# Software-pipelining of the seven-product FFN units: weight-block preparation split into parts and interleaved under chained PE, DVE and ACT order

A Trainium2 kernel in Tile, reviewed for correctness before it was run.

## The reference

~~~python
import jax, jax.numpy as jnp
from jax import lax
import numpy as np
D_MODEL = 1024
BATCH = 1
SEQ = 512
DEPTH = 2
CHUNK = 64
N_MIXERS = 2
N_SB_LAYERS = (DEPTH + 1) // 2
N_TM_LAYERS = DEPTH // 2
SB_HEADS = 16
SB_HEAD_DIM = D_MODEL // SB_HEADS
SB_QBLOCK = 128
TM_CHUNK = 128
TM_GROUPS = 8
TM_GROUP_DIM = D_MODEL // TM_GROUPS
D_FF = -(-8 * D_MODEL // (3 * 256)) * 256
EPS = 1e-6
kernel_name = "hybrid_stickbreak_tokenmlp_swiglu"
def rms_norm(x, g):
    xf = x.astype(jnp.float32)
    y = xf * lax.rsqrt(jnp.mean(xf * xf, axis=-1, keepdims=True) + EPS)
    return (y * g.astype(jnp.float32)).astype(x.dtype)
def layer_norm(x, g):
    xf = x.astype(jnp.float32)
    mu = jnp.mean(xf, axis=-1, keepdims=True)
    xc = xf - mu
    y = xc * lax.rsqrt(jnp.mean(xc * xc, axis=-1, keepdims=True) + EPS)
    return (y * g.astype(jnp.float32)).astype(x.dtype)
def ada_modulation(c, w, b):
    m = jax.nn.silu(c) @ w + b
    shift, scale, gate = jnp.split(m, 3, axis=-1)
    return shift[:, None, :], scale[:, None, :], gate[:, None, :]
def stick_breaking_attention(q, k, v):
    S = q.shape[2]
    scale = SB_HEAD_DIM ** -0.5
    outs = []
    for qb in range(S // SB_QBLOCK):
        q0 = qb * SB_QBLOCK
        kend = q0 + SB_QBLOCK
        z = jnp.einsum('bhtd,bhsd->bhts', q[:, :, q0:kend], k[:, :, :kend]).astype(jnp.float32) * scale
        t_idx = q0 + jnp.arange(SB_QBLOCK)[:, None]
        s_idx = jnp.arange(kend)[None, :]
        before = s_idx < t_idx
        log_beta = jax.nn.log_sigmoid(z)
        log_1m = jnp.where(before, jax.nn.log_sigmoid(-z), 0.0)
        later = lax.cumsum(log_1m, axis=3, reverse=True) - log_1m
        a = jnp.where(before, jnp.exp(log_beta + later), 0.0)
        outs.append(jnp.einsum('bhts,bhsd->bhtd', a.astype(v.dtype), v[:, :, :kend]))
    return jnp.concatenate(outs, axis=2)
def stick_breaking_mixer(h, w_qkv, w_o):
    B, S, D = h.shape
    qkv = (h @ w_qkv).reshape(B, S, 3, SB_HEADS, SB_HEAD_DIM)
    q = qkv[:, :, 0].transpose(0, 2, 1, 3)
    k = qkv[:, :, 1].transpose(0, 2, 1, 3)
    v = qkv[:, :, 2].transpose(0, 2, 1, 3)
    o = stick_breaking_attention(q, k, v)
    return o.transpose(0, 2, 1, 3).reshape(B, S, D) @ w_o
def token_mixing_mixer(h, w_in, ln_g, w_s, b_s, w_out):
    B, S, D = h.shape
    uv = jax.nn.gelu(h @ w_in)
    u, v = jnp.split(uv, 2, axis=-1)
    v = layer_norm(v, ln_g)
    n = S // TM_CHUNK
    v = v.reshape(B, n, TM_CHUNK, TM_GROUPS, TM_GROUP_DIM)
    pos = jnp.arange(TM_CHUNK)
    chunk_causal = (pos[:, None] // CHUNK) >= (pos[None, :] // CHUNK)
    ws = jnp.where(chunk_causal[None], w_s, 0.0).astype(v.dtype)
    sv = jnp.einsum('gts,bnsgc->bntgc', ws, v) + b_s.T[None, None, :, :, None]
    y = u * sv.reshape(B, S, D)
    return y @ w_out
def swiglu(h, w_gate, w_up, w_down):
    return (jax.nn.silu(h @ w_gate) * (h @ w_up)) @ w_down
def setup_inputs(seed: int = 0) -> dict:
    key = jax.random.key(seed)
    ks = jax.random.split(key, 24)
    D = D_MODEL
    def nrm(k, shape, s):
        return jax.random.normal(k, shape, jnp.float32) * s
    return {
        "x": nrm(ks[0], (BATCH, SEQ, D), 1.0),
        "c": nrm(ks[1], (BATCH, D), 1.0),
        "mix_ada_w": nrm(ks[2], (DEPTH, D, 3 * D), 0.5 * D ** -0.5),
        "mix_ada_b": nrm(ks[3], (DEPTH, 3 * D), 0.02),
        "mix_pre_g": 1.0 + nrm(ks[4], (DEPTH, D), 0.02),
        "mix_post_g": 1.0 + nrm(ks[5], (DEPTH, D), 0.02),
        "sb_w_qkv": nrm(ks[6], (N_SB_LAYERS, D, 3 * D), D ** -0.5),
        "sb_w_o": nrm(ks[7], (N_SB_LAYERS, D, D), D ** -0.5),
        "tm_w_in": nrm(ks[8], (N_TM_LAYERS, D, 2 * D), D ** -0.5),
        "tm_ln_g": 1.0 + nrm(ks[9], (N_TM_LAYERS, D), 0.02),
        "tm_w_s": nrm(ks[10], (N_TM_LAYERS, TM_GROUPS, TM_CHUNK, TM_CHUNK), TM_CHUNK ** -0.5),
        "tm_b_s": 1.0 + nrm(ks[11], (N_TM_LAYERS, TM_GROUPS, TM_CHUNK), 0.02),
        "tm_w_out": nrm(ks[12], (N_TM_LAYERS, D, D), D ** -0.5),
        "ffn_ada_w": nrm(ks[13], (DEPTH, D, 3 * D), 0.5 * D ** -0.5),
        "ffn_ada_b": nrm(ks[14], (DEPTH, 3 * D), 0.02),
        "ffn_pre_g": 1.0 + nrm(ks[15], (DEPTH, D), 0.02),
        "ffn_post_g": 1.0 + nrm(ks[16], (DEPTH, D), 0.02),
        "ffn_w_gate": nrm(ks[17], (DEPTH, D, D_FF), D ** -0.5),
        "ffn_w_up": nrm(ks[18], (DEPTH, D, D_FF), D ** -0.5),
        "ffn_w_down": nrm(ks[19], (DEPTH, D_FF, D), D_FF ** -0.5),
    }
def reference(x, c, mix_ada_w, mix_ada_b, mix_pre_g, mix_post_g, sb_w_qkv, sb_w_o,
              tm_w_in, tm_ln_g, tm_w_s, tm_b_s, tm_w_out, ffn_ada_w, ffn_ada_b,
              ffn_pre_g, ffn_post_g, ffn_w_gate, ffn_w_up, ffn_w_down):
    for i in range(DEPTH):
        shift, scale, gate = ada_modulation(c, mix_ada_w[i], mix_ada_b[i])
        h = rms_norm(x, mix_pre_g[i]) * (1.0 + scale) + shift
        j = i // N_MIXERS
        if i % N_MIXERS == 0:
            y = stick_breaking_mixer(h, sb_w_qkv[j], sb_w_o[j])
        else:
            y = token_mixing_mixer(h, tm_w_in[j], tm_ln_g[j], tm_w_s[j], tm_b_s[j], tm_w_out[j])
        x = x + gate * rms_norm(y, mix_post_g[i])
        shift, scale, gate = ada_modulation(c, ffn_ada_w[i], ffn_ada_b[i])
        h = rms_norm(x, ffn_pre_g[i]) * (1.0 + scale) + shift
        y = swiglu(h, ffn_w_gate[i], ffn_w_up[i], ffn_w_down[i])
        x = x + gate * rms_norm(y, ffn_post_g[i])
    return x
_drawn_inputs = setup_inputs
def setup_inputs(seed=0):
    import zlib
    import numpy as np
    out = dict(_drawn_inputs(seed))
    spreads = {}
    factors = {'mix_pre_g': 5.84,
     'mix_post_g': 6.536,
     'tm_ln_g': 59.49,
     'tm_b_s': 52.241,
     'ffn_pre_g': 5.039,
     'ffn_post_g': 22.288}
    for name, (base, spread) in spreads.items():
        noise = np.random.default_rng([zlib.crc32(name.encode()), seed]).standard_normal(out[name].shape)
        drawn = base * np.exp(spread * noise) if base else spread * noise
        out[name] = __import__('jax').numpy.asarray(drawn.astype(out[name].dtype))
    for name, factor in factors.items():
        out[name] = (out[name] * factor).astype(out[name].dtype)
    return out
~~~

## The kernel before

This version passed the check below.

Parts that the change does not touch are left out, as marked.

~~~python
from contextlib import ExitStack
import numpy as np
import concourse.bass as bass
import concourse.tile as tile
from concourse import mybir
from concourse._compat import with_exitstack
F32 = mybir.dt.float32
F32R = mybir.dt.float32r
AF = mybir.ActivationFunctionType
ALU = mybir.AluOpType
P = 128
T = 512
NT = T // P
D = 1024
KD = D // P
DFF = 2816
KF = DFF // P
NPAIR = 8
EPS = 1e-6
@with_exitstack
def trunk(ctx: ExitStack, tc: tile.TileContext, A: dict, out: bass.AP):
    nc = tc.nc
    consts = ctx.enter_context(tc.tile_pool(name="consts", bufs=1))
    wraw = ctx.enter_context(tc.tile_pool(name="wraw", bufs=2))
    wpool = ctx.enter_context(tc.tile_pool(name="wpool", bufs=5))
    adas = ctx.enter_context(tc.tile_pool(name="adas", bufs=1))
    npool = ctx.enter_context(tc.tile_pool(name="npool", bufs=2))
    small = ctx.enter_context(tc.tile_pool(name="small", bufs=4))
    s4 = ctx.enter_context(tc.tile_pool(name="s4", bufs=28))
    dram = ctx.enter_context(tc.tile_pool(name="dram", bufs=1, space=bass.MemoryType.DRAM))
    psum = ctx.enter_context(tc.tile_pool(name="psum", bufs=1, space=bass.MemoryType.PSUM))
    uid = [0]
    last_sqrt = [None]
    last_act = [None]
    def nm(s):
        uid[0] += 1
        return f"{s}_{uid[0]}"
    def slot(dt, name, a=2, b=512):
        return s4.tile([P, a, b], dt, tag="s4", name=nm(name))
    def bank(name, tag="b"):
        return psum.tile([P, 512], F32, tag=tag, bufs=6 if tag == "b" else 2, name=nm(name))
    pe = {"prev": None, "chain": False}
    class Written:
        def __init__(self, engine):
            self.engine, self.prev, self.chain, self.gate = engine, None, False, None
        def __getattr__(self, name):
            f = getattr(self.engine, name)
            def call(*a, **k):
                b = f(*a, **k)
                if self.chain and self.prev is not None:
                    order(b, self.prev)
                if self.gate is not None:
                    order(b, self.gate)
                self.prev = b
                return b
            return call
    dve, act = Written(nc.vector), Written(nc.scalar)
    def pe_op(b):
        if pe["chain"] and pe["prev"] is not None:
            order(b, pe["prev"])
        pe["prev"] = b
    def order(b, before):
        tc.add_manual_dep(
            b.ins, before.ins.name,
            mybir.DependencyInfo(mybir.DependencyClass.NoSync, mybir.DependencyReason.DATA),
            reason="order",
        )
    def mm(o, l, r, start, stop, after=None):
        b = nc.tensor.matmul(o, l, r, start=start, stop=stop, skip_group_check=True)
        pe_op(b)
        if after is not None:
            order(b, after)
    last_tp = [None]
    def transpose(o, i):
        last_tp[0] = nc.tensor.transpose(o, i, ident)
        pe_op(last_tp[0])
    def mm3(o, lh, ll, rh, rl, start, stop):
        mm(o, lh, rh, start, False)
        mm(o, lh, rl, False, False)
        mm(o, ll, rh, False, stop)
    def load(dst, src, queue=nc.sync):
        queue.dma_start(out=dst, in_=src)
    def split(hi, lo, src, hi_dve=False):
        if hi_dve:
            dve.tensor_copy(hi, src)
        else:
            act.activation(hi, src, AF.Copy)
        dve.tensor_tensor(lo, src, hi.bitcast(F32), ALU.subtract)
    stream = []
    got = []
    turn = [-1]
    wpools = [(wpool, 5)]
    fwork = {}
    raws = []
    def wload():
        src, a, b, key = stream[len(raws)]
        if src is None:
            raws.append(block_loads(key[1]))
            return
        raw = wraw.tile([P, a, b], F32, tag="raw", name=nm("raw"))
        load(raw[:], src)
        raws.append(raw)
    def wemit():
        n = len(got)
        src, a, b, key = stream[n]
        if len(raws) == n:
            wload()
        if src is None:
            if len(raws) == n + 1 < len(stream) and stream[n + 1][0] is None:
                wload()
            got.append(blocks(*raws[n]))
            return
        raw = raws[n]
        if dve.chain and len(raws) == n + 1 and stream[n + 1][0] is not None:
            wload()
        h, l = wtile(a, b, PLACE(key))
        split(h[:], l[:], raw[:])
        got.append((h, l))
    def placed(pool, first, at, a, b, tag):
        t = pool.tile([P, a * b + LINE], F32R, tag=tag, name=nm(tag))
        o = (first + at) % LINE
        return t[:, o : o + a * b].rearrange("p (a b) -> p a b", a=a)
    def wtile(a, b, at):
        turn[0] = (turn[0] + 1) % sum(c for _, c in wpools)
        pool, first = (wpools[0][0], 8) if turn[0] < wpools[0][1] else (wpools[1][0], 0)
        return tuple(
            placed(pool, first, p, a, b, tag) for tag, p in (("wh", at), ("wl", at + LOW[at]))
        )
    def block_loads(idx):
        x = wraw.tile([P, KD, P], F32, tag="raw", name=nm("rawx"))
        y = fwork["raw"].tile([P, KD, P], F32, tag="raw2", name=nm("rawy"))
        load(x[:], A["wx"][idx])
        load(y[:], A["wy"][idx])
        return x, y
    def blocks(xr, yr):
        fp = fwork["pool"]
        x = wtile(KD, P, NARROW)
        split(x[0][:], x[1][:], xr[:])
        b21 = [placed(fp, 0, NARROW + i * LOW[NARROW], 4, P, f"b21{i}") for i in range(2)]
        split(b21[0][:], b21[1][:], yr[:, 0:4, :])
        f13 = fp.tile([P, KD, P], F32, tag="f13", name=nm("f13"))
        add = dve.tensor_tensor(
            f13[:].rearrange("p (a k) f -> p a (k f)", a=2),
            xr[:].rearrange("p (a k) f -> p a (k f)", a=2),
            yr[:, 4:8, :].rearrange("p (a k) f -> p a (k f)", a=1).to_broadcast([P, 2, 512]),
            ALU.add,
        )
        order(add, ready[0])
        t13 = wtile(KD, P, NARROW)
        split(t13[0][:], t13[1][:], f13[:])
        f24 = fp.tile([P, KD, P], F32, tag="f24", bufs=1, name=nm("f24"))
        dve.tensor_tensor(f24[:, 0:4, :], f13[:, 0:4, :], xr[:, 4:8, :], ALU.add)
        dve.tensor_tensor(f24[:, 4:8, :], f24[:, 0:4, :], yr[:, 0:4, :], ALU.add)
        t24 = wtile(KD, P, NARROW)
        split(t24[0][:], t24[1][:], f24[:])
        def half(t, i):
            return lambda k: (t[0][:, 4 * i + k, :], t[1][:, 4 * i + k, :])
        return {
            "B11": half(x, 0), "B22": half(x, 1), "B21": half(b21, 0),
            "T1": half(t13, 0), "T3": half(t13, 1), "T2": half(t24, 0), "T4": half(t24, 1),
        }
    taken = [0]
    def wget(src, look=3):
        n = taken[0]
        taken[0] += 1
        while len(got) < min(n + 1 + look, len(stream)):
            wemit()
        assert stream[n][3] == src, (stream[n][3], src)
        return got[n]
    def wadd(key, a, b, *idx):
        ap = A[key]
        stream.append((ap[idx], a, b, (key,) + idx))
    NH = 3
    NU = 5
    LAST = (
        [("o", 0), ("o", 1), ("s", 2), ("o", 3), ("s", 4), ("o", 5), ("s", 6), ("o", 7), ("s", 8),
         ("o", 9), ("o", 10)],
        [("m", 2), ("o", 0), ("x", 2), ("s", 4), ("o", 1), ("s", 6), ("s", 5), ("s", 8), ("s", 7),
         ("o", 3), ("o", 9), ("o", 10)],
    )
    NLAST = 3
    LINE = 64
    WIDE, NARROW, MOVING = 0, 16, 48
    LOW = {WIDE: 0, NARROW: 32, MOVING: 32}
    HALVES = [("half", h, j) for h in range(2) for kind, j in LAST[h] if kind != "o"]
    def PLACE(key):
        return NARROW if key[0] in ("wgu", "win_u") else MOVING if key in HALVES else WIDE
    wadd("wv", 2, 512, 0, 0)
    wadd("wqk", 8, P, 0, 0)
    wadd("wv", 2, 512, 0, 1)
    wadd("wqk", 8, P, 0, 1)
    for j in range(2, 4):
        wadd("wv", 2, 512, 0, j)
# ... lines 194 to 200 left out
    for l in range(2):
        for f in range(NH):
            wadd("wgu", 8, P, l, f, 0)
            wadd("wgu", 8, P, l, f, 1)
        for f in range(NH, KF):
            stream.append((None, 0, 0, ("blocks", (l, f - NH))))
        if l == 0:
            for f in range(KF):
                wadd("wdown", 1, D, l, f)
        else:
            for half, items in enumerate(LAST):
                for kind, j in items:
                    if kind != "x":
                        stream.append((
                            A["wdown"][l, 2 * j : 2 * j + 2, :, 0, half * 512 : (half + 1) * 512]
                            .rearrange("f p c -> p f c"), 2, 512, ("half", half, j),
                        ))
        if l == 0:
# ... lines 219 to 227 left out
    st0 = tc.tile_pool(name="st0", bufs=1)
    stp = st0.__enter__()
    def ada0_raw(k):
        raw = stp.tile([P, 2, D + 2], F32, tag="ra", bufs=4, name=nm("ada0"))
# ... lines 232 to 237 left out
    pack = consts.tile([P, KD + P + 2 * KD], F32, name="pack")
    load(pack[:], A["pack"])
    cT, ident = pack[:, :KD], pack[:, KD : KD + P]
    cols = pack[:, KD + P :].rearrange("p (a b) -> p a b", a=2)
    x0 = [slot(F32, "x0", 1, 1024)[:, 0, :] for _ in range(NT)]
    for tt, xt in enumerate(x0):
        load(xt, A["x"][tt * P : (tt + 1) * P, :])
    ra = {0: ada0_raw(0)}
    wload()
    ra[1] = ada0_raw(1)
    wload()
    ra[2] = ada0_raw(2)
    raws.append(stp.tile([P, 2, 512], F32, name="rawv"))
    load(raws[2][:], stream[2][0])
    ra[3] = ada0_raw(3)
    ones_r = consts.tile([P, P], F32R, name="ones")[:]
    scr = stp.tile([P, D + 2], F32, name="scr")
    nc.gpsimd.memset(scr[:, D:], 1.0)
    pe["chain"] = dve.chain = act.chain = True
    epsb = consts.tile([P, 1], F32, name="epsb")
    dve.memset(epsb[:], EPS)
    sc = consts.tile([P, KD], F32, name="sc")
    act.activation(sc[:], cT, AF.Silu)
    act.preload_act_table_set("sqrt_and_others")
    lng = cols[:, 1, :]
    def ada_stt(acc, w, kk):
        dve.scalar_tensor_tensor(
            acc, w, sc[:, kk : kk + 1], acc, ALU.mult, ALU.add
        )
    ada = {}
    class Bg:
        def __init__(self, *parts, slots=False, queue=nc.sync):
            self.slots = slots
            self.queue = queue
            self.bank = lambda: bank("adaps", "p")
            self.parts = [
                (n, int(s), int(s) + (n != "G"), {"G": 2, "A": 1, "B": 0}[n]) for n, s in parts
            ]
            self.gen = self.run()
            self.todo = [(s, part, k) for _, _, s, part in self.parts for k in range(KD)]
            self.raws = []
        def ahead(self, n):
            while len(self.raws) < n:
                raw = fwork["raw"].tile([P, D], F32, tag="raw2", name=nm("rawada"))[:]
                load(raw, A["ada"][self.todo.pop(0)], self.queue)
                self.raws.append(raw)
        def run(self):
            for name, at, s, part in self.parts:
                acc = slot(F32, name, 1, D)[:, 0, :]
                ada[name, at] = acc
                nc.gpsimd.memset(acc, 0.0)
                load(acc[0:1, :], A["adab"][s, part], self.queue)
                for k in range(KD):
                    if self.slots:
# ... lines 292 to 300 left out
            for name, at, s, part in self.parts:
# ... lines 302 to 306 left out
                for b in range(2):
                    c = slice(b * 512, (b + 1) * 512)
                    h = adas.tile([P, 512], F32R, tag="acch", name=nm("acch"))
                    l = adas.tile([P, 512], F32R, tag="accl", name=nm("accl"))
# ... lines 311 to 320 left out
                    else:
                        dve.tensor_tensor(acc[:, c], ps[:], g[:, c], ALU.mult)
        def step(self, n=1):
            while n and next(self.gen, self) is not self:
                n -= 1
            return n
    def rms(part, first=None):
        bias = epsb
        if first is not None:
            bias = small.tile([P, 1], F32, tag="ss", name=nm("ss"))
            dve.tensor_scalar(bias[:], first, 1.0 / D, EPS, ALU.mult, ALU.add)
        sd = small.tile([P, 1], F32, tag="sd", name=nm("sd"))
        last_sqrt[0] = act.activation(sd[:], part, AF.Sqrt, bias=bias[:], scale=1.0 / D)
        r = small.tile([P, 1], F32, tag="r", name=nm("r"))
        return sd, r
    def new_hT():
        return [
            (slot(F32R, "hTh"), slot(F32R, "hTl")) for _ in range(KD // 2)
        ]
    def hTk(hT, k, lo, n):
        h, l = hT[k // 2]
        return h[:, k % 2, lo : lo + n], l[:, k % 2, lo : lo + n]
    def hB(hT, k, lo, n):
        h, l = hT[lo // 256, k // 4]
        lo %= 256
        return h[:, k % 4, lo : lo + n], l[:, k % 4, lo : lo + n]
    def unread():
        return fwork["pool"].tile([P, D], F32, tag="f24", bufs=1, name=nm("junk"))
    def boundary(s, tt, y, xin, hT, S, tag):
        junk = unread()
        halves = [slice(0, 512), slice(512, D)]
        sq = [small.tile([P, 1], F32, tag=f"sq{hf}", name=nm("sq")) for hf in range(2)]
        t = npool.tile([P, D], F32, tag="n", name=nm("t"))
# ... lines 354 to 366 left out
        xd[tt] = dram.tile([P, D], F32, tag=f"x{tt}", bufs=2, name=nm("xd"))
        nc.gpsimd.dma_start(out=xd[tt][:], in_=x)
        sx = small.tile([P, 1], F32, tag="sx", name=nm("sx"))
# ... lines 370 to 395 left out
    def sums(S, tt, a):
# ... lines 397 to 402 left out
        f, g = [npool.tile([P, 2, 4, P], F32, tag="n", name=nm("fs")) for _ in range(2)]
        c0, c1 = [S["c", q][:, :, c] for q in range(2)]
        def part(n, f):
            split(S[n][0][:, :, c], S[n][1][:, :, c], f)
        dve.tensor_tensor(f[:, 0], c0, a[0], ALU.subtract)
# ... lines 408 to 420 left out
    def out_proj(s, nk, get_act, wkey, J, bg, hT, nxt=(), pre=None, S=None, steps=0, bg2=None):
# ... lines 422 to 424 left out
        y = [[None, None] for _ in range(NT)]
        def step(k, tt, a, w, halves=(0, 1)):
            for hf in halves:
                if k == 0 or k == mid and tt == last:
# ... lines 429 to 495 left out
    def square0(tt, engine):
        junk = npool.tile([P, D], F32, tag="n", name=nm("junk"))
        sx = small.tile([P, 1], F32, tag="sx", name=nm("sx"))
# ... lines 499 to 504 left out
        return sx
    def norm0(tt, sd, r1):
        dve.reciprocal(r1[:], sd[:])
        dve.tensor_scalar(x0[tt], x0[tt], r1[:, 0:1], None, ALU.mult)
# ... lines 509 to 525 left out
    V = [[slot(F32, "V") for _ in range(2)] for _ in range(2)]
    def v_step(vb, hf, k, w):
        for part in range(2):
            v_part(vb, k, w, part)
    def v_part(vb, k, w, part, es=None):
        for es in [es] if es else [range(2 - part)]:
            for tt in range(NT):
# ... lines 533 to 541 left out
    def ada_row(k, i):
        if i == 0:
            ab[k] = small.tile([P, 2], F32, tag="ab", name=nm("ab"))
# ... lines 545 to 647 left out
    cc = stp.tile([P, P], F32, name="cc")
# ... lines 649 to 652 left out
    fwork["raw"] = ctx.enter_context(tc.tile_pool(name="wraw2", bufs=2))
    v_evac(vb, 0)
    o8 = []
    with tc.tile_pool(name="att", bufs=1) as att, tc.tile_pool(name="att2", bufs=6) as att2:
        qk = {}
        own = [slice(0, 64), slice(64, P)]
        qlow = att.tile([P, 2, 2, T], F32R, name="qlow")
# ... lines 660 to 708 left out
        NEARLY = 4
        FIRST = (4, 4, 6)
        FILLS = ((2, 3, 2, 3, 2, 3, 1),) * 5 + (
            (2, 2, 2, 2, 2, 2, 0), (4, 2, 1, 1, 0, 0, 0), (3, 0, 2, 0, 2, 1, 0),
        )
        SUMS = ((1, 0, 1, 0, 1, 0, 0),) * 4 + ((1, 1, 1, 0, 1, 0, 0), (1, 1, 1, 0, 0, 0, 1)) + ((1, 1, 1, 1, 1, 1, 0), (1, 0, 1, 0, 1, 1, 0))
# ... lines 715 to 718 left out
        tri = att.tile([P, T + P], F32, name="tri")
# ... lines 720 to 722 left out
        minus = att.tile([P, 1], F32, name="minus")
        nc.gpsimd.memset(minus[:], -1.0)
        def v_next(hf):
            after = [npool.tile([P, 2, 512], F32, tag="n", name=nm("after")) for _ in range(2)]
# ... lines 727 to 735 left out
        def attend(i):
# ... lines 737 to 745 left out
            def scores(js):
                q, kt = qk[i]
                offs, N = layout(js)
                for h in range(2):
                    for j in js:
                        o, n = offs[j], T - P * j
                        js_ = slice(j * P, (j + 1) * P)
                        mm(
                            zb[h][:, o : o + n], q[:, h, js_], kt[:, h, j * P : T],
                            j == js[0], False,
                        )
                        mm(
                            zb[h][:, o : o + n], qlow[:, i % 2, h, js_], kt[:, h, j * P : T],
                            False, True,
                        )
                wide = js[0] != 2
                g = att.tile(
                    [P, 2, N], F32, tag=f"ga{wide}",
                    bufs=3 if wide else 1, name=nm("ga"),
                )
                with tc.issue_after(table.ins):
                    for h in range(2):
                        last_act[0] = act.activation(g[:, h, :N], zb[h][:, :N], AF.Sigmoid, scale=-1.0)
                m = 0 if len(js) == 2 else P
                for h in range(2):
                    dve.tensor_tensor_scan(
                        g[:, h, :], g[:, h, :], tri[:, m : m + N], 1.0, ALU.mult, ALU.max,
                    )
                for j in js:
                    weights[j] = (g, offs[j])
            turned = {}
            def flip(blocks, h):
                ps = tw[h]
                n = 0
                for jj, js in blocks:
                    for j in js:
                        g, o = weights[j]
# ... lines 783 to 785 left out
                ar = att2.tile([P, T], F32, tag="ar", name=nm("ar"))
                act.activation(ar[:, :n], ps[:, :n], AF.Identity, bias=minus[:])
                turned[blocks, h] = ar
            def values():
                for blocks in (LATE, *EARLY):
                    n = 0
                    for jj, js in blocks:
                        w = len(js) * P
                        for h in range(2):
                            mm(
                                av[own[h], js[0] * P : js[0] * P + w],
                                V[vhf][jj // 2][:, jj % 2, vc][:, own[h]],
                                turned[blocks, h][:, n : n + w],
                                blocks is LATE and n == 0, blocks is EARLY[1] and jj == 3,
                            )
                        n += w
            def finish():
                o = slot(F32R, "o")
                o8.append(o)
                split(o[:, 0, :], o[:, 1, :], av[:])
            return scores, flip, values, finish
        pe["chain"] = True
        evac_q(0, pq0)
        evac_k(0, pk0)
        B31, B2, B0 = (3, 1), (2,), (0,)
        LATE = ((2, (2,)), (3, (2, 3)))
        EARLY = ((0, (0,)), (1, (0, 1))), ((2, (0, 1)), (3, (0, 1)))
        step_v = v_next(0)
        vb = [bank("v1") for _ in range(NT)]
        zb = [bank("z") for _ in range(2)]
        bg.bank = None
        cur = attend(0)
        for k in range(KD):
            if k % 2 == 0:
                wv = wget(("wv", 1, k // 2))
            v_step(vb, 1, k, wv)
            if k in (1, 4):
# ... lines 823 to 825 left out
            if k < 4:
                bg.step(1)
        v_evac(vb, 1)
        tw = [bank("tw") for _ in range(2)]
        av = bank("av")
        spare = bank("spare")
        bg.bank = lambda: spare
        dve.chain = act.chain = True
        fill(6)
        cur[0](B0)
        for n in FIRST:
            fill(n)
        for i in range(NPAIR):
            scores, flip, values, finish = cur
            more = i + 1 < NPAIR
            if more:
                cur = attend(i + 1)
            F = iter(zip(FILLS[i], SUMS[i]))
            def rest():
                n, sums = next(F)
                fill(n)
                bg.step(sums)
            for group, js in zip((LATE, *EARLY), (B31, B2, B0)):
                flip(group, 0)
                flip(group, 1)
                rest()
                if more:
                    cur[0](js)
                rest()
            values()
            finish()
            rest()
            if i == 1:
                step_v = v_next(1)
            if i in (2, 3):
                step_v(i - 2)
        for _ in fgen:
            bg.step(1)
        bg.step(99)
        pe["chain"] = dve.chain = act.chain = False
    wpool2 = ctx.enter_context(tc.tile_pool(name="wpool2", bufs=1))
    wpools.append((wpool2, 1))
    def act_split(src):
        t = slot(F32R, "as")
        split(t[:, 0, :], t[:, 1, :], src)
        return t[:, 0, :], t[:, 1, :]
    fpool = ctx.enter_context(tc.tile_pool(name="fpool", bufs=2))
    fwork["pool"] = fpool
    class Ffn:
        def __init__(self, s, li, hT, S):
            self.s, self.li, self.hT, self.S = s, li, hT, S
            self.act = []
            self.ws = {}
        def w(self, f, look):
            if f not in self.ws:
                self.ws[f] = [wget(("wgu", self.li, f, e), look) for e in range(2)]
            return self.ws[f]
        def unit(self, f, lo, n, look=3):
            w = self.w(f, look)
            g = bank("gu")
            gp, up = g[:, :n], g[:, n:]
            for pb, ww in ((gp, w[0]), (up, w[1])):
                for k in range(KD):
                    h, l = hB(self.hT, k, lo, n)
                    mm3(pb, ww[0][:, k, :], ww[1][:, k, :], h, l, k == 0, k == KD - 1)
            def evac():
                if f // 2 == len(self.act):
                    self.act.append(slot(F32, "act"))
                st = fpool.tile([P, 768], F32, tag="e", name=nm("silu"))
                last_act[0] = act.activation(st[:, :n], gp, AF.Silu)
                dve.tensor_tensor(
                    self.act[f // 2][:, f % 2, lo : lo + n], st[:, :n], up, ALU.mult
                )
            return evac
        def first(self):
            return [lambda f=f: self.unit(f, 0, 256, 2 if f != 1 else 0) for f in range(NH)]
        def seven(self, f):
            W = wget(("blocks", (self.li, f - NH)), 1)
            R1, R2, R3 = [bank(n)[:, :256] for n in ("r1", "r2", "r3")]
            S = {n: (lambda k, t=self.S[n]: (t[0][:, k, :], t[1][:, k, :])) for n in "1234"}
            S["A11"] = lambda k: hB(self.hT, k, 0, 256)
            S["A12"] = lambda k: hB(self.hT, k + 4, 0, 256)
            S["A22"] = lambda k: hB(self.hT, k + 4, 256, 256)
            def product(o, a, b, start, stop):
                for k in range(4):
                    h, l = S[a](k)
                    wh, wl = W[b](k)
                    mm3(o, wh, wl, h, l, start and k == 0, stop and k == 3)
            e = fpool.tile([P, 3, 256], F32, tag="e", name=nm("e"))
            gu = npool.tile([P, 2, T], F32, tag="n", name=nm("gu"))
            lo, hi = slice(0, 256), slice(256, T)
            s1, u1, s5 = [e[:, i, :] for i in range(3)]
            product(R1, "A11", "B11", True, False)
            act.activation(s1, R1, AF.Copy)
            product(R2, "A12", "B21", True, True)
            dve.tensor_tensor(gu[:, 0, lo], R2, s1, ALU.add)
            product(R3, "1", "T1", True, False)
            act.activation(s5, R3, AF.Copy)
            product(R1, "2", "T2", False, False)
            act.activation(u1, R1, AF.Copy)
            product(R3, "4", "B22", False, True)
            dve.tensor_tensor(gu[:, 1, lo], R3, u1, ALU.subtract)
            product(R1, "3", "T3", False, False)
            dve.tensor_tensor(gu[:, 1, hi], s5, R1, ALU.subtract)
            def rest():
                product(R1, "A22", "T4", False, True)
                act.activation(gu[:, 0, lo], gu[:, 0, lo], AF.Silu)
                last_act[0] = act.activation(gu[:, 0, hi], R1, AF.Silu)
                if f // 2 == len(self.act):
                    self.act.append(slot(F32, "act"))
                dve.tensor_tensor(
                    self.act[f // 2][:, f % 2, :], gu[:, 0, :], gu[:, 1, :], ALU.mult
                )
            return rest
        def run(self, bg0, bg, bg2, steps, nhT, nxt, nS=None):
            for f in range(NH):
                self.unit(f, 256, 256)()
            for f in range(NH, KF):
                self.seven(f)()
                if f % 3:
                    bg0.step(1)
            bg0.step(99)
            if self.li == 1:
                return self.last()
            out_proj(
                self.s, KF, lambda k: act_split(self.act[k // 2][:, k % 2, :]),
                lambda k: ("wdown", self.li, k), 4, bg, nhT, nxt, None, nS, steps, bg2,
            )
        def last(self):
            W, T, AS, SS = {}, {}, {}, {}
            def prepare(half, kind, j):
                if kind == "x":
                    return
                a = self.act[j]
                raw = None
                W[half, j] = w = wget(("half", half, j), 0)
                AS[half, j] = slot(F32R, "as"), slot(F32R, "as")
                split(AS[half, j][0][:], AS[half, j][1][:], a[:])
                if kind == "o":
                    return
                raw = raws[taken[0] - 1][:].rearrange("p f (c n) -> p (f c) n", c=2)
                t = fpool.tile([P, 4, 256], F32, tag="f13", name=nm("tf"))
                dve.tensor_tensor(
                    t[:, 0:2, :], raw[:, 0:4:3, :], raw[:, 1:2, :].to_broadcast([P, 2, 256]), ALU.add
                )
                dve.tensor_tensor(t[:, 2, :], t[:, 0, :], raw[:, 3, :], ALU.add)
                dve.tensor_tensor(t[:, 3, :], t[:, 2, :], raw[:, 2, :], ALU.add)
                T[half, j] = wtile(4, 256, MOVING)
                split(T[half, j][0][:], T[half, j][1][:], t[:])
                if j in SS:
                    return
                lo, hi = slice(0, 256), slice(256, 512)
                f = npool.tile([P, 4, 256], F32, tag="n", name=nm("sf"))
                dve.tensor_tensor(f[:, 0, :], a[:, 0, lo], a[:, 0, hi], ALU.subtract)
                dve.scalar_tensor_tensor(
                    f[:, 1, :], f[:, 0, :], -1.0, a[:, 1, hi], ALU.mult, ALU.subtract
                )
                dve.tensor_tensor(
                    f[:, 2:4, :], f[:, 1:2, :].to_broadcast([P, 2, 256]), a[:, :, lo], ALU.add
                )
                SS[j] = slot(F32R, "S", 4, 256), slot(F32R, "S", 4, 256)
                split(SS[j][0][:], SS[j][1][:], f[:])
            halves = [slice(0, 512), slice(512, D)]
            begun = {}
            def one(X, tt, c, a, w):
                o = X[:, c]
                mm(o, a[0], w[0], id(X) not in begun, False)
                begun[id(X)] = X
                mm(o, a[0], w[1], False, False)
                mm(o, a[1], w[0], False, False)
            def plain(X, half, j, tts, n=slice(0, 512)):
                for tt in tts:
                    for f in range(2):
                        c = slice(tt * P, (tt + 1) * P)
                        one(
                            X[tt], tt, n, [t[:, f, c] for t in AS[half, j]],
                            [t[:, f, n] for t in W[half, j]],
                        )
            def seven(X, M, half, j, kinds):
                def a(f, h):
                    return lambda sub: [
                        t[:, f, h * 256 + sub * P : h * 256 + (sub + 1) * P] for t in AS[half, j]
                    ]
                def s(n):
                    return lambda sub: [t[:, n, sub * P : (sub + 1) * P] for t in SS[j]]
                def b(f, c):
                    return [t[:, f, c * 256 : (c + 1) * 256] for t in W[half, j]]
                def u(n):
                    return [t[:, n, :] for t in T[half, j]]
                lo, hi = slice(0, 256), slice(256, 512)
                if "m" in kinds:
                    for m, at, w in (
                        (0, a(0, 0), b(0, 0)), (1, s(1), u(2)), (2, s(2), u(0)), (3, s(0), u(1)),
                    ):
                        for sub in range(2):
                            one(M[m], sub, (lo, hi)[sub], at(sub), w)
                if "x" in kinds:
                    for tt, c, at, w in (
                        (0, lo, a(1, 0), b(1, 0)), (0, hi, s(3), b(1, 1)), (2, lo, a(1, 1), u(3)),
                    ):
                        for sub in range(2):
                            one(X[tt + sub], sub, c, at(sub), w)
            def joined(M):
                K = [slot(F32, "K") for _ in range(2)]
                m = [t[:].rearrange("p (s n) -> p s n", s=2) for t in M]
                lo, hi = slice(0, 256), slice(256, 512)
                e = fpool.tile([P, 3, 256], F32, tag="e", name=nm("s5"))[:, 0:2, :]
                u1 = fpool.tile([P, 3, 256], F32, tag="e", name=nm("u1"))[:, 0:2, :]
                act.activation(K[0][:, :, lo], m[0], AF.Copy)
                act.activation(e, m[2], AF.Copy)
                dve.tensor_tensor(u1, m[1], K[0][:, :, lo], ALU.add)
                dve.tensor_tensor(K[1][:, :, lo], m[3], u1, ALU.add)
                dve.tensor_tensor(K[0][:, :, hi], e, u1, ALU.subtract)
                dve.tensor_tensor(K[1][:, :, hi], e, K[1][:, :, lo], ALU.subtract)
                return [K[tt // 2][:, tt % 2, :] for tt in range(NT)]
            items = [(half, *i) for half in range(2) for i in LAST[half]]
            ready = 0
            Y, sq = [], [[], []]
            def ahead(n):
                nonlocal ready
                while ready < min(n + 3, len(items)):
                    prepare(*items[ready])
                    ready += 1
            n = 0
            for half in range(2):
                X = [bank("X") for _ in range(NT)]
                M = [bank("M", "b" if i < 2 else "p") for i in range(4)]
                left = sum(k in "sx" for k, _ in LAST[half])
                tail = items[-NLAST:] if half else []
                while n < len(items) and items[n][0] == half and items[n] not in tail:
                    ahead(n)
                    _, kind, j = items[n]
                    n += 1
                    if kind == "o":
                        plain(X, half, j, range(NT))
                    else:
                        seven(X, M, half, j, "mx" if kind == "s" else kind)
                        left -= kind != "m"
                        if left == 0:
                            K = joined(M)
                            left = -1
                if half:
                    break
                junk = unread()
                for tt in range(NT):
                    dve.tensor_tensor(K[tt], X[tt][:], K[tt], ALU.add)
                    sq[0].append(small.tile([P, 1], F32, tag="sq0", name=nm("sq")))
                    act.activation(junk[:, halves[0]], K[tt], AF.Square, accum_out=sq[0][tt][:])
                    dve.tensor_tensor(K[tt], K[tt], ada["G", 3][:, halves[0]], ALU.mult)
                Y = K
            ahead(len(items))
            sqrt_table()
            junk = unread()
# ... lines 1079 to 1081 left out
            for tt in range(NT):
                parts = [slice(0, 512)] if tt < 3 else [slice(0, 256), slice(256, 512)]
                x, first = xs[tt], sq[0][tt]
                t = npool.tile([P, 512], F32, tag="n", name=nm("t"))
# ... lines 1086 to 1088 left out
                for o, n in zip(into, parts):
# ... lines 1090 to 1094 left out
                    sq1 = small.tile([P, 1], F32, tag="sq1", name=nm("sq"))
                    act.activation(junk[:, n], K[tt][:, n], AF.Square, accum_out=sq1[:])
                    if n.stop < 512:
                        both = small.tile([P, 1], F32, tag="sq", name=nm("sq"))
# ... lines 1099 to 1106 left out
    u4 = []
    def u_unit(hT, m, lo, n, w):
        ub = bank("u")
        for k in range(KD):
# ... lines 1111 to 1124 left out
    STEPS = 2
# ... lines 1126 to 1131 left out
    def gmlp(bg, hT, nhT, nS, nxt):
        wsr = wraw.tile([P, KD, P], F32, tag="raw", name="wsr")
# ... lines 1134 to 1169 left out
        st = small.tile([P, NT, 2, 6], F32, tag="bns", bufs=1, name=nm("bns"))
        mv = small.tile([P, NT, 2], F32, tag="mv", bufs=1, name=nm("mv"))
# ... lines 1172 to 1178 left out
        sd = small.tile([P, NT], F32, tag="sd4", bufs=1, name=nm("sd4"))
        act.activation(sd[:], mv[:, :, 1], AF.Sqrt, bias=epsb[:])
        r = small.tile([P, NT], F32, tag="r4", bufs=1, name=nm("r4"))
# ... lines 1182 to 1189 left out
        def mix(m):
# ... lines 1191 to 1198 left out
            t = fpool.tile([P, 768], F32, tag="e", name=nm("svt"))[:, :T]
# ... lines 1200 to 1208 left out
        pre = {"w": [], "y": {0: [None, None], 3: [None, None]}}
        def part(k):
            w = wget(("wout", k), 2)
            pre["w"].append(w)
# ... lines 1213 to 1244 left out
def _layout(i):
    f = np.ascontiguousarray
    def fout(w):
        m = w.shape[1] // P
        return w.reshape(KD, P, m, P).transpose(2, 1, 0, 3)
    def blocks(a, b):
        return (
            np.concatenate([a[:, :, :4], b[:, :, 4:]], 2),
# ... lines 1253 to 1301 left out
def kernel(**inputs):
# ... lines 1303 to 1307 left out
    for k, v in _layout(i).items():
        arrays["in_" + k] = v
        aps[k] = nc.dram_tensor("in_" + k, v.shape, mybir.dt.from_np(v.dtype), kind="ExternalInput").ap()
    out = nc.dram_tensor("out_0", (T, D), F32, kind="ExternalOutput").ap()
# ... lines 1312 to 1316 left out
~~~

## The change

The conversion of one weight block (`blocks`) is cut into ten named steps, so that the block for unit f+1 can be prepared between the products of unit f. The closing product, gate and multiply of unit f move into the start of unit f+1, which lets PE run on while DVE and ACT evacuate. Program order is pinned on all three engines for the whole loop. The look-ahead of the last plain unit drops by one so that exactly one block is ready at entry.

~~~diff
--- before.py
+++ after.py
@@ -132,33 +132,56 @@
         load(x[:], A["wx"][idx])
         load(y[:], A["wy"][idx])
         return x, y
     def blocks(xr, yr):
+        parts, W = block_parts(xr, yr)
+        for n in ("xh", "xl", "bh", "bl", "f13", "t13h", "t13l", "f24", "t24h", "t24l"):
+            b = parts[n]()
+            if n == "f13":
+                order(b, ready[0])
+        return W
+    def block_parts(xr, yr):
         fp = fwork["pool"]
-        x = wtile(KD, P, NARROW)
-        split(x[0][:], x[1][:], xr[:])
-        b21 = [placed(fp, 0, NARROW + i * LOW[NARROW], 4, P, f"b21{i}") for i in range(2)]
-        split(b21[0][:], b21[1][:], yr[:, 0:4, :])
-        f13 = fp.tile([P, KD, P], F32, tag="f13", name=nm("f13"))
-        add = dve.tensor_tensor(
-            f13[:].rearrange("p (a k) f -> p a (k f)", a=2),
-            xr[:].rearrange("p (a k) f -> p a (k f)", a=2),
-            yr[:, 4:8, :].rearrange("p (a k) f -> p a (k f)", a=1).to_broadcast([P, 2, 512]),
-            ALU.add,
-        )
-        order(add, ready[0])
-        t13 = wtile(KD, P, NARROW)
-        split(t13[0][:], t13[1][:], f13[:])
-        f24 = fp.tile([P, KD, P], F32, tag="f24", bufs=1, name=nm("f24"))
-        dve.tensor_tensor(f24[:, 0:4, :], f13[:, 0:4, :], xr[:, 4:8, :], ALU.add)
-        dve.tensor_tensor(f24[:, 4:8, :], f24[:, 0:4, :], yr[:, 0:4, :], ALU.add)
-        t24 = wtile(KD, P, NARROW)
-        split(t24[0][:], t24[1][:], f24[:])
-        def half(t, i):
-            return lambda k: (t[0][:, 4 * i + k, :], t[1][:, 4 * i + k, :])
-        return {
-            "B11": half(x, 0), "B22": half(x, 1), "B21": half(b21, 0),
-            "T1": half(t13, 0), "T3": half(t13, 1), "T2": half(t24, 0), "T4": half(t24, 1),
+        t = {}
+        def high(n, src):
+            return act.activation(t[n][0][:], src, AF.Copy)
+        def low(n, src):
+            return dve.tensor_tensor(t[n][1][:], src, t[n][0][:].bitcast(F32), ALU.subtract)
+        def xh():
+            t["x"] = wtile(KD, P, NARROW)
+            return high("x", xr[:])
+        def bh():
+            t["b"] = [placed(fp, 0, NARROW + i * LOW[NARROW], 4, P, f"b21{i}") for i in range(2)]
+            return high("b", yr[:, 0:4, :])
+        def f13():
+            t["f13"] = f = fp.tile([P, KD, P], F32, tag="f13", name=nm("f13"))
+            return dve.tensor_tensor(
+                f[:].rearrange("p (a k) f -> p a (k f)", a=2),
+                xr[:].rearrange("p (a k) f -> p a (k f)", a=2),
+                yr[:, 4:8, :].rearrange("p (a k) f -> p a (k f)", a=1).to_broadcast([P, 2, 512]),
+                ALU.add,
+            )
+        def t13h():
+            t["t13"] = wtile(KD, P, NARROW)
+            return high("t13", t["f13"][:])
+        def f24():
+            t["f24"] = f = fp.tile([P, KD, P], F32, tag="f24", bufs=1, name=nm("f24"))
+            dve.tensor_tensor(f[:, 0:4, :], t["f13"][:, 0:4, :], xr[:, 4:8, :], ALU.add)
+            return dve.tensor_tensor(f[:, 4:8, :], f[:, 0:4, :], yr[:, 0:4, :], ALU.add)
+        def t24h():
+            t["t24"] = wtile(KD, P, NARROW)
+            return high("t24", t["f24"][:])
+        parts = {
+            "xh": xh, "xl": lambda: low("x", xr[:]),
+            "bh": bh, "bl": lambda: low("b", yr[:, 0:4, :]),
+            "f13": f13, "t13h": t13h, "t13l": lambda: low("t13", t["f13"][:]),
+            "f24": f24, "t24h": t24h, "t24l": lambda: low("t24", t["f24"][:]),
+        }
+        def half(n, i):
+            return lambda k: (t[n][0][:, 4 * i + k, :], t[n][1][:, 4 * i + k, :])
+        return parts, {
+            "B11": half("x", 0), "B22": half("x", 1), "B21": half("b", 0),
+            "T1": half("t13", 0), "T3": half("t13", 1), "T2": half("t24", 0), "T4": half("t24", 1),
         }
     taken = [0]
     def wget(src, look=3):
         n = taken[0]
@@ -877,9 +900,9 @@
             self.act = []
             self.ws = {}
         def w(self, f, look):
             if f not in self.ws:
-                self.ws[f] = [wget(("wgu", self.li, f, e), look) for e in range(2)]
+                self.ws[f] = [wget(("wgu", self.li, f, e), look - (f + 1 == NH) * e) for e in range(2)]
             return self.ws[f]
         def unit(self, f, lo, n, look=3):
             w = self.w(f, look)
             g = bank("gu")
@@ -898,54 +921,98 @@
                 )
             return evac
         def first(self):
             return [lambda f=f: self.unit(f, 0, 256, 2 if f != 1 else 0) for f in range(NH)]
-        def seven(self, f):
-            W = wget(("blocks", (self.li, f - NH)), 1)
-            R1, R2, R3 = [bank(n)[:, :256] for n in ("r1", "r2", "r3")]
+        def sevens(self, bg0):
             S = {n: (lambda k, t=self.S[n]: (t[0][:, k, :], t[1][:, k, :])) for n in "1234"}
             S["A11"] = lambda k: hB(self.hT, k, 0, 256)
             S["A12"] = lambda k: hB(self.hT, k + 4, 0, 256)
             S["A22"] = lambda k: hB(self.hT, k + 4, 256, 256)
-            def product(o, a, b, start, stop):
-                for k in range(4):
-                    h, l = S[a](k)
-                    wh, wl = W[b](k)
-                    mm3(o, wh, wl, h, l, start and k == 0, stop and k == 3)
-            e = fpool.tile([P, 3, 256], F32, tag="e", name=nm("e"))
-            gu = npool.tile([P, 2, T], F32, tag="n", name=nm("gu"))
             lo, hi = slice(0, 256), slice(256, T)
-            s1, u1, s5 = [e[:, i, :] for i in range(3)]
-            product(R1, "A11", "B11", True, False)
-            act.activation(s1, R1, AF.Copy)
-            product(R2, "A12", "B21", True, True)
-            dve.tensor_tensor(gu[:, 0, lo], R2, s1, ALU.add)
-            product(R3, "1", "T1", True, False)
-            act.activation(s5, R3, AF.Copy)
-            product(R1, "2", "T2", False, False)
-            act.activation(u1, R1, AF.Copy)
-            product(R3, "4", "B22", False, True)
-            dve.tensor_tensor(gu[:, 1, lo], R3, u1, ALU.subtract)
-            product(R1, "3", "T3", False, False)
-            dve.tensor_tensor(gu[:, 1, hi], s5, R1, ALU.subtract)
-            def rest():
-                product(R1, "A22", "T4", False, True)
+            pe["chain"] = dve.chain = act.chain = True
+            last = None
+            W = wget(("blocks", (self.li, 0)), 0)
+            for f in range(NH, KF):
+                more = f + 1 < KF
+                if more:
+                    n = taken[0]
+                    taken[0] += 1
+                    assert len(got) == n and stream[n][3] == ("blocks", (self.li, f + 1 - NH))
+                    if len(raws) == n:
+                        wload()
+                    parts, nextW = block_parts(*raws[n])
+                    got.append(nextW)
+                    if len(raws) == n + 1 and stream[n + 1][0] is None:
+                        wload()
+                else:
+                    parts, nextW = {}, None
+                def part(*names):
+                    for n in names:
+                        if n in parts:
+                            parts[n]()
+                def product(o, a, b, start, stop, W=W):
+                    for k in range(4):
+                        h, l = S[a](k)
+                        wh, wl = W[b](k)
+                        mm3(o, wh, wl, h, l, start and k == 0, stop and k == 3)
+                R1, R2, R3 = [bank(n)[:, :256] for n in ("r1", "r2", "r3")]
+                e = fpool.tile([P, 3, 256], F32, tag="e", name=nm("e"))
+                gu = npool.tile([P, 2, T], F32, tag="n", name=nm("gu"))
+                s1, u1, s5 = [e[:, i, :] for i in range(3)]
+                def up_hi(gu=gu, s5=s5, R1=R1):
+                    dve.tensor_tensor(gu[:, 1, hi], s5, R1, ALU.subtract)
+                def close(R1=R1, product=product):
+                    product(R1, "A22", "T4", False, True)
+                def gate_hi(gu=gu, R1=R1):
+                    last_act[0] = act.activation(gu[:, 0, hi], R1, AF.Silu)
+                def joined(f=f, gu=gu):
+                    if f // 2 == len(self.act):
+                        self.act.append(slot(F32, "act"))
+                    dve.tensor_tensor(
+                        self.act[f // 2][:, f % 2, :], gu[:, 0, :], gu[:, 1, :], ALU.mult
+                    )
+                product(R1, "A11", "B11", True, False)
+                if last:
+                    last[0]()
+                part("f13", "f24")
+                if last:
+                    last[1]()
+                act.activation(s1, R1, AF.Copy)
+                part("t13h")
+                if last:
+                    last[2]()
+                part("t24h", "t13l")
+                if last:
+                    last[3]()
+                product(R2, "A12", "B21", True, True)
+                dve.tensor_tensor(gu[:, 0, lo], R2, s1, ALU.add)
+                part("bh")
                 act.activation(gu[:, 0, lo], gu[:, 0, lo], AF.Silu)
-                last_act[0] = act.activation(gu[:, 0, hi], R1, AF.Silu)
-                if f // 2 == len(self.act):
-                    self.act.append(slot(F32, "act"))
-                dve.tensor_tensor(
-                    self.act[f // 2][:, f % 2, :], gu[:, 0, :], gu[:, 1, :], ALU.mult
-                )
-            return rest
+                part("bl")
+                product(R3, "1", "T1", True, False)
+                act.activation(s5, R3, AF.Copy)
+                part("t24l")
+                product(R1, "2", "T2", False, False)
+                part("xh")
+                act.activation(u1, R1, AF.Copy)
+                part("xl")
+                if not more:
+                    wemit()
+                if f % 3:
+                    bg0.step(1)
+                product(R3, "4", "B22", False, True)
+                dve.tensor_tensor(gu[:, 1, lo], R3, u1, ALU.subtract)
+                product(R1, "3", "T3", False, False)
+                last = up_hi, close, gate_hi, joined
+                W = nextW
+            for step in last:
+                step()
+            pe["chain"] = dve.chain = act.chain = False
+            bg0.step(99)
         def run(self, bg0, bg, bg2, steps, nhT, nxt, nS=None):
             for f in range(NH):
                 self.unit(f, 256, 256)()
-            for f in range(NH, KF):
-                self.seven(f)()
-                if f % 3:
-                    bg0.step(1)
-            bg0.step(99)
+            self.sevens(bg0)
             if self.li == 1:
                 return self.last()
             out_proj(
                 self.s, KF, lambda k: act_split(self.act[k // 2][:, k % 2, :]),
~~~

## The check

The check is the build for the chip, then a run in the instruction-level simulator with its race detector on. The run must end, and the outputs must be finite and agree with the reference within bounds. The ways it can end:

A. it passes
B. a data race: two accesses to the same memory (SBUF, PSUM or DRAM) that nothing orders, a PSUM bank conflict among them
C. a semaphore race: a wait that different increments can meet, or an increment or clear that is not ordered with a wait and can change what the wait sees
D. deadlock or hang: instructions wait on each other for ever, whether the build finds the cycle, the simulator stops, or the run times out
E. NaN or inf turns up in an output or on the way
F. wrong values: finite, but they differ from the reference by more than the check allows
G. a read of memory that was never written or still holds another tile's data, or an access out of bounds
H. the build refuses the kernel: no space, an operand or instruction that the hardware rules do not allow, or a check of the builder such as low-precision accumulation
I. the chip stops the program with an error

## The review, before the run

**Bookkeeping of stream, got and raws.** Let base be the index of the first `wgu` entry of a layer.
- For f=2 the look is now 2 for e=0 and 1 for e=1. Both reach `got` length base+7, which is the six `wgu` pairs and block 0.
- `wget(("blocks", (self.li, 0)), 0)` therefore emits nothing, and `assert len(got) == n` holds for block 1.
- The `wemit` of block 0 has already loaded raw 1, so each trip loads one raw ahead.
- At f=20 the next entry is not a block, so nothing is loaded. At f=21 `wemit()` emits the first `wdown` or `half` entry, as the old look of 1 did. Because `dve.chain` is set it also loads one more raw, and that fits `raw` with 2 slots.

**Weight slots (6: wpool 5, wpool2 1).**
- Block 0 takes turns x, t13, t24. Later blocks take t13, t24, x. The three tiles of a block take the slots freed by the three tiles six turns back.
- Block 1 replaces f1e1, f2e0 and f2e1, which `unit(f, 256, 256)` has finished reading.
- Block 2 replaces block 0's x (last read by "B22"), t13 (last read by "T3") and t24 (last read by "T4" in `close`).
- `close` comes before `t13h`, `t24h` and `xh` in the trip.
- From block 3 on, a block replaces the three tiles of the block two back: all three are written after the `close` that frees the last of them. The low halves are written in the same order: `t13l`, `t24l`, `xl`.

**All ten parts are called** in each trip with `more`. `W` of the next trip looks up `t[n]` lazily, after the parts have filled it. `product` binds `W=W`, and `close`, `up_hi`, `gate_hi` and `joined` bind their tiles as defaults, so late binding does no harm.

**PSUM.**
- R1 of unit f lives into trip f+1 until `gate_hi`. R2 and R3 are freed inside trip f. At most four of the six "b" banks are live.
- `up_hi` reads R1 after "T3" and is emitted before `close` adds to it. Tile orders the write after the read.
- `s1` reads R1 before the "2" product, and `s5` reads R3 before "4", as before. Each bank holds one accumulation group with its own start.

**Work tiles.**
- `e` (2): the old s5 is read by `up_hi` before the new s1 is written.
- `gu` (2): `joined` of f-1 precedes the first write of the new `gu`.
- `f24` (1): `t24h` and `t24l` precede the next trip's `f24`. `f13` and `b21` have two slots each.
- `raw`: x of block n is freed by `xl` in its own trip. y of block n is freed by `bl`.

**Chains.** Every chained instruction depends only on instructions and slot releases that come earlier in the emitted order. For example, ACT's `gate_hi` waits for `close`, which waits for DVE's `up_hi`, and all three are emitted in that order. The edges therefore form no cycle.

**Shared tag raw2.** This deserves the least trust. If `bg0.step(1)` takes its ada rows through `ahead`, it loads them into the same two slots as y, now under a fixed DVE order; part of `Bg.run` is not shown.
- With one row consumed per step, the row takes the slot that `bl` has just freed, and y of the next block already has the other.
- With one row kept ahead across trips, y of block n+2 waits for y of n+1 to be freed at `bl`, before the next trip's `f13`. Trips with f%3==0 also go through.
- Only two or more rows kept ahead would block. `ahead` pops `todo` without a guard, which makes a deep prefetch unlikely.

**s4 slots (28).**
- Six for hT after the plain units, eight for S and up to eleven for act make 25, which leaves three for ada sums.
- The last act slot is now requested after the last unit's A11 product, which frees two hT slots. Demand is no tighter than before.

**Dropped order on `ready[0]`.** It remains for block 0. Later `f13` adds are chained behind `unit` work that already follows it.

**Numerics.** Operands, the order of accumulation inside each bank, and the high/low splits are unchanged. Silu of the low half only moves earlier, after its own add. No DVE instruction takes two PSUM inputs. Shapes match the old code.

Chances: A 0.84, B 0.01, C 0.01, D 0.08, E 0.01, F 0.02, G 0.01, H 0.02, I 0.00.

Forecast: A.

## The result

The version passed the check. It also gave the right result on a Trainium2 chip.

## Which parts matter

Each of these was run through the same check:

- the change without its part at lines 881 to 881 (from `self.ws[f] = [wget(("wgu", self.li, f, e), look) for e in range(2)]`) of the kernel before: was refused by the build ("AssertionError:  /   line 1380, in kernel: trunk(tc, aps, out) /   line 1306, in trunk: f0.run(")

## Why

**Entry count of the stream.** Call the first `wgu` entry of a layer base.
- The calls for f=0 and f=1 ask for at most base+4 entries in `got`. For f=2, e=0, `wget` has n = base+4 and look 2, so `got` grows to base+7: six `wgu` pairs and block 0.
- For e=1, n is base+5. With `look - (f + 1 == NH) * e` the target is base+5+1+1 = base+7, and nothing more is emitted.
- `sevens` then takes block 0 with look 0 and finds `len(got) == n` at base+7.
- With the old look of 2 the target is base+8. Block 1 would already be converted, and `assert len(got) == n` would compare base+8 with base+7.

The run without that line decides this. The build stopped with an `AssertionError` under `f0.run(`. The printed error carries no message, which fits this assert and not the one in `wget`, which prints a pair.

**R1 across the trip boundary.** R1 is started by "A11", read into `s1`, extended by "2", read into `u1`, extended by "3", read by `up_hi`, extended by "T4" in `close`, and read by `gate_hi`.
- The last three now run inside the next trip, or after the loop for the last unit, but still in that emitted order, so Tile's read-write tracking keeps `up_hi` ahead of `close`.
- The Trainium skill's PSUM page allows a synchronised read of a partial sum in mid-group.
- R1, R2 and R3 have separate banks, so the `start` of one cannot clear the bits of another. With the old R1 at most four of six "b" banks are live.
- Emitting `close` before `up_hi` would put A22·T4 into the upper half of the up projection. Not run.

**Closures carried over a trip.** `close(R1=R1, product=product)` and `product(..., W=W)` freeze the bank and the weights of unit f. Without `product=product`, `close` would find the next trip's function and use the next block's `T4`, which exists by then. The result would be finite and wrong. Not run.

**Weight slots.** Block 0 takes turns x, t13, t24 and later blocks t13, t24, x, over six slots.
- Block 2 lands on block 0's three tiles. From block 3 on, each block's three tiles land on the three tiles of the block two back: x, t13 and t24.
- That t24 tile is last read by `close`, called as `last[1]()`, and `part("t24h", "t13l")` comes after it.
- High and low halves are first written in the same order as the turns.

**Scratch tiles.**
- `f24` has one slot. `t24h` and `t24l` both read it before the next trip's `f24`.
- `gu` and `e` have two slots. `joined` and `up_hi` of unit f come before the first writes of unit f+1's `gu` and `e`.

**Pinned order on three engines.** In the shown code each chained instruction needs only results and slots from earlier in the emitted order. For instance `close` (PE) follows `up_hi` (DVE), and `gate_hi` (ACT) follows `close`. All edges point backward, so no cycle closes.

**What is not settled.** The body of `Bg.run` is partly absent, so how many `raw2` rows it holds beside the y loads cannot be counted. The pass shows that the order works, not its margin. No run above removed the defaults, moved a part or dropped a chain.

## On a chip

The result states that this version also gave the right values on a Trainium2 chip, so correctness there is not left open for the inputs that were run. Nothing shown gives its speed, or says whether the interleaving gains time.

## The review in hindsight

The forecast was right. The step that the extra run bears out is the count "Both reach `got` length base+7" together with "and `assert len(got) == n` holds for block 1". The run with the old look restored was refused by the build with an assertion, as that arithmetic implies.

One link in the count was left unsaid. `run` calls `self.unit(f, 256, 256)` with the default look of 3, which at f=2, e=0 would ask for base+8 entries. It does no harm because `first` has already filled `self.ws`, so `if f not in self.ws` skips the `wget`. The lines that call `first` are left out above, so the review was relying on that call order.

The `raw2` paragraph marked what the shown code leaves open. It gave a condition for a block, two or more rows kept ahead, which was not run, instead of claiming a proof that the shown code does not allow.

## What to carry to other kernels

When a loop takes over the prefetching that a shared helper used to do, count how far the helper has already run at loop entry, with its look-ahead and any cached earlier calls. Here one entry too many made the build fail. When work of trip f is deferred into trip f+1, check that each closure binds its buffers and weights when it is defined, and that every read of a partial sum is still emitted before the product that adds to it.
